# Filler matmuls on the tensor engine around the second half's mixer-output transposes, with a selectable PSUM bank

A Trainium2 kernel in raw Bass, reviewed for correctness before it was run.

## The reference

~~~python
import math
import jax, jax.numpy as jnp
from jax import lax
import numpy as np
D_MODEL = 1024
BATCH = 1
SEQ = 1024
DEPTH = 1
CHUNK = 64
D_MIX = D_MODEL
W_GROUP = D_MIX // 4
GMLP_GROUPS = 4
GMLP_DG = W_GROUP // GMLP_GROUPS
GMLP_CHUNK = 128
DSA_HEADS = 4
DSA_HEAD_DIM = W_GROUP // DSA_HEADS
IDX_HEADS = 8
IDX_DIM = 32
DSA_TOPK = 256
DSA_QBLK = 128
POOL_GROUPS = 4
POOL_DG = W_GROUP // POOL_GROUPS
POOL_WINDOWS = (2, 4, 8, 16)
SWA_HEADS = 4
SWA_KV_HEADS = 2
SWA_HEAD_DIM = W_GROUP // SWA_HEADS
SWA_WINDOW = 128
REL_BUCKETS = 32
REL_MAX_DIST = 1024
D_FF = 2816
CONV_WIDTH = 3
EPS = 1e-6
NEG_INF = -1e30
IN_WIDTHS = (2 * W_GROUP,
             W_GROUP, W_GROUP, W_GROUP,
             IDX_HEADS * IDX_DIM, IDX_DIM, IDX_HEADS,
             W_GROUP,
             W_GROUP,
             SWA_KV_HEADS * SWA_HEAD_DIM,
             SWA_KV_HEADS * SWA_HEAD_DIM)
N_IN = (2 * W_GROUP + 3 * W_GROUP + IDX_HEADS * IDX_DIM + IDX_DIM + IDX_HEADS
        + W_GROUP + W_GROUP + 2 * SWA_KV_HEADS * SWA_HEAD_DIM)
kernel_name = "hybrid_parallel_mixer_streaming_encoder"
def _rms(x):
    xf = x.astype(jnp.float32)
    return (xf * lax.rsqrt(jnp.mean(xf * xf, axis=-1, keepdims=True) + EPS)).astype(x.dtype)
def rms_norm(x, g):
    return _rms(x) * g
def rel_bucket(rel):
    nb = REL_BUCKETS // 2
    max_exact = nb // 2
    ret = jnp.where(rel > 0, nb, 0)
    n = jnp.abs(rel)
    nf = jnp.maximum(n, 1).astype(jnp.float32)
    large = max_exact + (jnp.log(nf / max_exact) / math.log(REL_MAX_DIST / max_exact)
                         * (nb - max_exact)).astype(jnp.int32)
    large = jnp.minimum(large, nb - 1)
    return ret + jnp.where(n < max_exact, n, large)
def gmlp_mixer(z, ws, bs):
    bsz, seq = z.shape[:2]
    z = jax.nn.gelu(z)
    u, vv = z[..., :W_GROUP], z[..., W_GROUP:]
    vf = vv.reshape(bsz, seq, GMLP_GROUPS, GMLP_DG).astype(jnp.float32)
    mu = vf.mean(-1, keepdims=True)
    var = jnp.mean((vf - mu) ** 2, axis=-1, keepdims=True)
    vn = ((vf - mu) * lax.rsqrt(var + EPS)).astype(z.dtype)
    vn = vn.reshape(bsz, seq // GMLP_CHUNK, GMLP_CHUNK, GMLP_GROUPS, GMLP_DG)
    pos_chunk = jnp.arange(GMLP_CHUNK) // CHUNK
    mask = pos_chunk[:, None] >= pos_chunk[None, :]
    s = jnp.einsum('gij,bnjgd->bnigd', jnp.where(mask, ws, 0), vn) + bs.T[:, :, None]
    return u * s.reshape(bsz, seq, W_GROUP)
def dsa_mixer(q, k, v, qi, ki, wi, rel_tab):
    bsz, seq = q.shape[:2]
    topk = min(DSA_TOPK, seq // 4)
    nblk = seq // DSA_QBLK
    key_chunk = jnp.arange(seq) // CHUNK
    def to_blocks(a):
        return jnp.moveaxis(a.reshape(bsz, nblk, DSA_QBLK, *a.shape[2:]), 1, 0)
    def one_block(args):
        qi_b, wi_b, q_b, blk = args
        qpos = blk * DSA_QBLK + jnp.arange(DSA_QBLK)
        qchunk = qpos // CHUNK
        admissible = key_chunk[None, :] <= qchunk[:, None]
        dots = jnp.einsum('bqhd,bsd->bqhs', qi_b, ki).astype(jnp.float32) * (IDX_DIM ** -0.5)
        score = jnp.einsum('bqh,bqhs->bqs', wi_b.astype(jnp.float32) * (IDX_HEADS ** -0.5),
                           jax.nn.relu(dots))
        score = jnp.where(admissible[None], score, -jnp.inf)
        _, idx = lax.top_k(score, topk)
        valid = (idx // CHUNK) <= qchunk[None, :, None]
        k_sel = jax.vmap(lambda a, i: a[i])(k, idx)
        v_sel = jax.vmap(lambda a, i: a[i])(v, idx)
        bias = rel_tab[rel_bucket(idx - qpos[None, :, None])]
        logits = (jnp.einsum('bqhd,bqkhd->bqhk', q_b, k_sel).astype(jnp.float32)
                  * (DSA_HEAD_DIM ** -0.5) + jnp.moveaxis(bias, -1, 2).astype(jnp.float32))
        logits = jnp.where(valid[:, :, None, :], logits, NEG_INF)
        p = jax.nn.softmax(logits, axis=-1)
        return jnp.einsum('bqhk,bqkhd->bqhd', p.astype(v.dtype), v_sel)
    outs = lax.map(one_block, (to_blocks(qi), to_blocks(wi), to_blocks(q), jnp.arange(nblk)))
    return jnp.moveaxis(outs, 0, 1).reshape(bsz, seq, DSA_HEADS * DSA_HEAD_DIM)
def pool_mixer(z, w, scale):
    bsz, seq = z.shape[:2]
    zf = z.astype(jnp.float32)
    cs = jnp.cumsum(zf, axis=1)
    count = jnp.arange(1, seq + 1, dtype=jnp.float32)[:, None]
    outs = []
    for g, win in enumerate(POOL_WINDOWS):
        sl = slice(g * POOL_DG, (g + 1) * POOL_DG)
        c_g = cs[..., sl]
        lower = jnp.pad(c_g, ((0, 0), (win, 0), (0, 0)))[:, :seq]
        outs.append((c_g - lower) / jnp.minimum(count, win) - zf[..., sl])
    pooled = jnp.concatenate(outs, axis=-1).astype(z.dtype).reshape(bsz, seq, POOL_GROUPS, POOL_DG)
    y = jnp.einsum('bsgc,gcd->bsgd', pooled, w).reshape(bsz, seq, W_GROUP)
    return y * scale
def _shift_chunks(a, s):
    if s == 0:
        return a
    pad = [(0, 0)] * a.ndim
    pad[1] = (s, 0)
    return jnp.pad(a, pad)[:, :a.shape[1]]
def swa_mixer(q, k, v, sinks, rel_tab):
    bsz, seq = q.shape[:2]
    nc = seq // CHUNK
    nband = SWA_WINDOW // CHUNK
    gq = SWA_HEADS // SWA_KV_HEADS
    qc = q.reshape(bsz, nc, CHUNK, SWA_KV_HEADS, gq, SWA_HEAD_DIM)
    kc = k.reshape(bsz, nc, CHUNK, SWA_KV_HEADS, SWA_HEAD_DIM)
    vc = v.reshape(bsz, nc, CHUNK, SWA_KV_HEADS, SWA_HEAD_DIM)
    kb = jnp.concatenate([_shift_chunks(kc, s) for s in range(nband - 1, -1, -1)], axis=2)
    vb = jnp.concatenate([_shift_chunks(vc, s) for s in range(nband - 1, -1, -1)], axis=2)
    i = jnp.arange(CHUNK)[:, None]
    j = jnp.arange(nband * CHUNK)[None, :]
    rel = j - (nband - 1) * CHUNK - i
    bias = jnp.moveaxis(rel_tab[rel_bucket(rel)], -1, 0).reshape(
        SWA_KV_HEADS, gq, CHUNK, nband * CHUNK).astype(jnp.float32)
    logits = (jnp.einsum('bnqkgd,bnjkd->bnkgqj', qc, kb).astype(jnp.float32)
              * (SWA_HEAD_DIM ** -0.5) + bias)
    key_chunk = jnp.arange(nc)[:, None] - (nband - 1) + (jnp.arange(nband * CHUNK) // CHUNK)[None, :]
    logits = jnp.where((key_chunk >= 0)[None, :, None, None, None, :], logits, NEG_INF)
    sink = sinks.astype(jnp.float32).reshape(SWA_KV_HEADS, gq)[:, :, None, None]
    m = jnp.maximum(logits.max(-1, keepdims=True), sink)
    e = jnp.exp(logits - m)
    p = e / (e.sum(-1, keepdims=True) + jnp.exp(sink - m))
    out = jnp.einsum('bnkgqj,bnjkd->bnqkgd', p.astype(v.dtype), vb)
    return out.reshape(bsz, seq, SWA_HEADS * SWA_HEAD_DIM)
def conv_glu(h, w_up, conv_w, conv_b, w_down):
    a, gate = jnp.split(h @ w_up, 2, axis=-1)
    a = lax.conv_general_dilated(a, conv_w[:, None, :], window_strides=(1,),
                                 padding=((CONV_WIDTH - 1, 0),),
                                 dimension_numbers=('NWC', 'WIO', 'NWC'),
                                 feature_group_count=D_FF) + conv_b
    return (jax.nn.gelu(a) * gate) @ w_down
def setup_inputs(seed: int = 0) -> dict:
    key = jax.random.key(seed)
    ks = jax.random.split(key, 20)
    def nrm(k, shape, s):
        return jax.random.normal(k, shape, jnp.float32) * s
    return {
        "x": nrm(ks[0], (BATCH, SEQ, D_MODEL), 1.0),
        "c": nrm(ks[1], (BATCH, D_MODEL), 1.0),
        "w_ada": nrm(ks[2], (DEPTH, D_MODEL, 6 * D_MODEL), 0.5 * D_MODEL ** -0.5),
        "b_ada": nrm(ks[3], (DEPTH, 6 * D_MODEL), 0.01),
        "norm1_g": 1.0 + nrm(ks[4], (DEPTH, D_MODEL), 0.02),
        "norm2_g": 1.0 + nrm(ks[5], (DEPTH, D_MODEL), 0.02),
        "w_in": nrm(ks[6], (DEPTH, D_MODEL, N_IN), D_MODEL ** -0.5),
        "gmlp_ws": nrm(ks[7], (DEPTH, GMLP_GROUPS, GMLP_CHUNK, GMLP_CHUNK), GMLP_CHUNK ** -0.5),
        "gmlp_bs": 1.0 + nrm(ks[8], (DEPTH, GMLP_GROUPS, GMLP_CHUNK), 0.02),
        "pool_w": nrm(ks[9], (DEPTH, POOL_GROUPS, POOL_DG, POOL_DG), POOL_DG ** -0.5),
        "pool_scale": 0.5 + nrm(ks[10], (DEPTH, W_GROUP), 0.1),
        "swa_sinks": nrm(ks[11], (DEPTH, SWA_HEADS), 0.5),
        "rel_bias": nrm(ks[12], (REL_BUCKETS, DSA_HEADS + SWA_HEADS), 0.5),
        "mix_out_g": 1.0 + nrm(ks[13], (DEPTH, D_MIX), 0.02),
        "w_out": nrm(ks[14], (DEPTH, D_MIX, D_MODEL), D_MIX ** -0.5),
        "ffn_w_up": nrm(ks[15], (DEPTH, D_MODEL, 2 * D_FF), D_MODEL ** -0.5),
        "ffn_conv_w": nrm(ks[16], (DEPTH, CONV_WIDTH, D_FF), CONV_WIDTH ** -0.5),
        "ffn_conv_b": nrm(ks[17], (DEPTH, D_FF), 0.01),
        "ffn_w_down": nrm(ks[18], (DEPTH, D_FF, D_MODEL), D_FF ** -0.5),
        "final_g": 1.0 + nrm(ks[19], (D_MODEL,), 0.02),
    }
def reference(x, c, w_ada, b_ada, norm1_g, norm2_g, w_in, gmlp_ws, gmlp_bs, pool_w, pool_scale,
              swa_sinks, rel_bias, mix_out_g, w_out, ffn_w_up, ffn_conv_w, ffn_conv_b, ffn_w_down,
              final_g):
    bsz, seq, _ = x.shape
    offs = np.cumsum(IN_WIDTHS)[:-1].tolist()
    cond = jax.nn.silu(c)
    for l in range(DEPTH):
        mod = cond @ w_ada[l] + b_ada[l]
        sh1, sc1, g1, sh2, sc2, g2 = [m[:, None, :] for m in jnp.split(mod, 6, axis=-1)]
        h = rms_norm(x, norm1_g[l]) * (1.0 + sc1) + sh1
        z = h @ w_in[l]
        za, zq, zk, zv, zqi, zki, zwi, zc, zdq, zdk, zdv = jnp.split(z, offs, axis=-1)
        ya = gmlp_mixer(za, gmlp_ws[l], gmlp_bs[l])
        yb = dsa_mixer(zq.reshape(bsz, seq, DSA_HEADS, DSA_HEAD_DIM),
                       zk.reshape(bsz, seq, DSA_HEADS, DSA_HEAD_DIM),
                       zv.reshape(bsz, seq, DSA_HEADS, DSA_HEAD_DIM),
                       zqi.reshape(bsz, seq, IDX_HEADS, IDX_DIM), zki, zwi,
                       rel_bias[:, :DSA_HEADS])
        yc = pool_mixer(zc, pool_w[l], pool_scale[l])
        yd = swa_mixer(zdq.reshape(bsz, seq, SWA_HEADS, SWA_HEAD_DIM),
                       zdk.reshape(bsz, seq, SWA_KV_HEADS, SWA_HEAD_DIM),
                       zdv.reshape(bsz, seq, SWA_KV_HEADS, SWA_HEAD_DIM),
                       swa_sinks[l], rel_bias[:, DSA_HEADS:])
        y = _rms(jnp.stack([ya, yb, yc, yd], axis=2)).reshape(bsz, seq, D_MIX) * mix_out_g[l]
        x = x + g1 * (y @ w_out[l])
        h = rms_norm(x, norm2_g[l]) * (1.0 + sc2) + sh2
        x = x + g2 * conv_glu(h, ffn_w_up[l], ffn_conv_w[l], ffn_conv_b[l], ffn_w_down[l])
    return rms_norm(x, final_g)
_drawn_inputs = setup_inputs
def setup_inputs(seed=0):
    import zlib
    import numpy as np
    out = dict(_drawn_inputs(seed))
    spreads = {}
    factors = {'b_ada': 3.544,
     'norm1_g': 5.956,
     'norm2_g': 8.0,
     'gmlp_bs': 8.0,
     'swa_sinks': 8.0,
     'mix_out_g': 8.0,
     'ffn_conv_b': 8.0,
     'final_g': 2.83}
    for name, (base, spread) in spreads.items():
        noise = np.random.default_rng([zlib.crc32(name.encode()), seed]).standard_normal(out[name].shape)
        drawn = base * np.exp(spread * noise) if base else spread * noise
        out[name] = __import__('jax').numpy.asarray(drawn.astype(out[name].dtype))
    for name, factor in factors.items():
        out[name] = (out[name] * factor).astype(out[name].dtype)
    return out
~~~

## The kernel before

This version passed the check below.

Parts that the change does not touch are left out, as marked.

~~~python
from contextlib import ExitStack
import numpy as np
import concourse.bass as bass
from concourse import mybir
F32 = mybir.dt.float32
F32R = mybir.dt.float32r
F16 = mybir.dt.float16
I32 = mybir.dt.int32
U8 = mybir.dt.uint8
ALU = mybir.AluOpType
ACT = mybir.ActivationFunctionType
AX = mybir.AxisListType.X
P = 128
D = 1024
S = 1024
KD = D // P
NBLK = S // P
HALF = 512
HB = HALF // P
W = 256
DFF = 2816
NF = DFF // P
GROUPS = (8, 8, 6)
EPS = 1e-6
NEG = -1e30
IDX_HEADS, IDX_DIM = 8, 32
HEADS, HD = 4, 64
TOPK = 256
ROUNDS = TOPK // 8
DROP_BLOCK = 2
DROP_ROUNDS = (3 * P - TOPK) // 8
NO_KEY = -3.0e38
TAKEN = -3.4e38
TAKEN_BELOW = -3.2e38
U_QI, U_KIWI, U_Q, U_K, U_V, U_C, U_DQ, U_DK, U_DV, U_A = 0, 2, 3, 5, 7, 9, 11, 13, 14, 15
N_IN = 19
N_OUT = KD
N_FFN = 2 * NF + len(GROUPS) * KD
N_HALF = N_OUT + N_FFN
N_UNITS = N_IN + N_HALF
WI_COL = 32
TOP_BLOCKS = range(2, NBLK)
LATE_BLOCKS = range(HB, NBLK)
SEARCHES = (range(4, 6), range(6, 8))
SEARCH_STEPS = 35
BASE = 16512
# ... lines 47 to 55 left out
def build(nc, a, out):
    with ExitStack() as ctx:
        def at(name, shape, offset):
            return nc.alloc_sbuf_tensor_at(name, shape, F32, offset=BASE + offset)
        def sem(name):
            return ctx.enter_context(nc.semaphore(name))
        RA, RB, RC, RD, RE, RG, RH = 0, 65536, 98304, 131072, 155648, 163840, 180736
        RM = RH + 24576
# ... lines 64 to 140 left out
        def small(name, shape):
# ... lines 142 to 144 left out
            return t
        ident = small("ident", [P, P])
        ws_t = small("ws_t", [P, 4, P])
        pool_s = small("pool_s", [P, W])
# ... lines 149 to 187 left out
        ps = ctx.enter_context(nc.psum_tensor("ps", [P, 8, 512], F32))
# ... lines 189 to 192 left out
        f_dram = nc.dram_tensor("f_dram", (8, S + P), F32, kind="Internal")
        bias_rows = bass.AP(tensor=f_dram, offset=0, ap=[[1, P], [S + P, HEADS], [1, HALF]])
        qi_dram = nc.dram_tensor("qi_dram", (2, IDX_HEADS, IDX_DIM, S), F32, kind="Internal")
        qk_dram = nc.dram_tensor("qk_dram", (2, 2 * HEADS, HD, S), F32, kind="Internal")
# ... lines 197 to 315 left out
        DOTS = dot_chunks()
# ... lines 317 to 330 left out
        N_SEQ = N_IN + 2 * N_HALF
        N_FIRST = 4
        DOT_UNIT = 5
        DOT_STEPS = len(DOTS) // IDX_HEADS
        FIN_BANKS = (4, 0)
        IDLE_BANK = 5
        FIRST_LATE = HEADS * HB
        U_POOL = 14
        GATE_BANKS = (2, 3, 6, 7)
        Y_BANKS = ((6, 7, 2, 3, 4, 5, 0, 1), (6, 7, 0, 1, 6, 7, 0, 1))
        Y_GROUPS = (0, 2, 3, 1)
        Y_ORDER = tuple(2 * m + i for m in Y_GROUPS for i in range(2))
        PAIRS = 2 * HB
        BEHIND = 2
        ADA_UNIT = 3
        EARLY = [b for b in TOP_BLOCKS if b not in LATE_BLOCKS]
        TOP_STEPS = N_IN - DOT_UNIT
# ... lines 348 to 373 left out
        def _(sp):
            sp.dma_start(cond[:], a["c"].partition_broadcast(P)).then_inc(c_loaded, 16)
            xs = a["x"].rearrange("(k p) s -> p k s", p=P)
            for i in range(4):
                sp.dma_start(x_sb[:, 2 * i:2 * i + 2], xs[:, 2 * i:2 * i + 2]).then_inc(x_loaded[i], 16)
                if i == 0:
                    sp.dma_start(rel[:], a["rel_bias"]).then_inc(rel_loaded, 16)
                    sp.dma_start(onehot[:], a["onehot"]).then_inc(rel_loaded, 16)
            for name, dst in (("b_ada", b_ada), ("norm_g", norm_g), ("ident", ident)):
                sp.dma_start(dst[:], a[name]).then_inc(first_params_loaded, 16)
            w = a["w"].rearrange("u p k c -> u p (k c)")
# ... lines 385 to 430 left out
            for b in range(2):
                sp.wait_ge(dsa_logits_ready, HEADS * (b + 1))
                load_queries(sp, b + 2)
            def loads(first, count, h):
                with sp.Fori(0, count // 2, 1) as i:
                    for j in range(2):
                        sp.wait_ge(w_lo_ready, first + j - 1 + 2 * i)
# ... lines 438 to 474 left out
        def _(pool):
# ... lines 476 to 574 left out
            for h in range(2):
                nb = half_base(h)
                def pairs(base, count):
                    with pool.Fori(0, count, 1) as i:
                        for j in (2, 3):
                            w_lo_unit((base + j) % 2, base + j + 1 + 2 * i)
# ... lines 581 to 592 left out
                for g, nf, nu, nd, f0 in group_bases(h):
                    F = 2 + NF * h + f0
# ... lines 595 to 617 left out
        def _(act):
# ... lines 619 to 646 left out
            act.activation(rms_x[:], ps[:, 4:6].rearrange("p b c -> p (b c)"), ACT.Copy).then_inc(rms_kept, 1)
            def split_tiles(t0, n0, count, tmp, hi_t, bias, after):
                for g in range(count):
                    act.wait_ge(norm_scaled, t0 + g + 1)
                    act.activation(r(hi_t(g)), tmp[:, g % 2], ACT.Identity, bias=bias(g)).then_inc(norm_hi, 1)
# ... lines 652 to 662 left out
            def relus(quad):
# ... lines 664 to 668 left out
                b = DOTS[i][0]
                if b + 2 < NBLK and DOTS[i + 1][0] != b:
                    stack_queries(b + 2)
            def pool_scale(row, sums, win):
# ... lines 673 to 800 left out
            for h in range(2):
                nb = half_base(h)
                def exps(i):
                    b = i // 2
                    for e in range(2):
                        hd = 2 * (i % 2) + e
                        I = HEADS * b + hd
# ... lines 808 to 928 left out
                J = 4 * KD * h
# ... lines 930 to 971 left out
                for g, nf, nu, nd, f0 in group_bases(h):
                    F = 2 + NF * h + f0
                    if (h, g) == (0, 2):
                        for f in range(nf):
                            I = FIRST_LATE + 2 * f
# ... lines 977 to 988 left out
                        for k in range(KD):
                            I = FIRST_LATE + 2 * nf + k
# ... lines 991 to 1027 left out
        def _(dve):
            def vlink(ins):
                link(dve, dve_chain, ins)
            def add_squares(n0, count, ring, acc):
                for n in range(n0, n0 + count):
                    dve.wait_ge(squares_ready, n + 1)
                    dve.tensor_tensor(acc, acc, ring[:, n % 2], ALU.add).then_inc(squares_added, 1)
# ... lines 1035 to 1085 left out
            dve.wait_ge(params_loaded, 16 * 8)
            def split_tiles(t0, n0, count, make, tmp, lo_t, shift):
                if n0:
                    dve.wait_ge(norm_lo, n0)
                make(0).then_inc(norm_scaled, 1)
                for g in range(count):
                    if g + 1 < count:
                        if g >= 1:
                            dve.wait_ge(norm_lo, n0 + g)
# ... lines 1095 to 1111 left out
            def accumulate(quad):
                for i in range(4 * quad, 4 * quad + 4):
# ... lines 1114 to 1119 left out
                    else:
                        dve.wait_ge(scores_added, i)
                        dve.scalar_tensor_tensor(out=dst, in0=ps[:, 4 + i % 4, 0:n], scalar=wgt, in1=dst,
                                                 op0=ALU.mult, op1=ALU.add).then_inc(scores_added, 1)
                if h == IDX_HEADS - 1 and k0 + n == P * (b + 1):
                    dve.wait_ge(scores_added, 4 * quad + 4)
                    vlink(dve.memset(score[0:64, SC[b] + P * (b + 1) - 64:SC[b] + P * (b + 1)], -NO_KEY if b == DROP_BLOCK else NO_KEY))
# ... lines 1127 to 1227 left out
            for step in range(TOP_STEPS):
                if step < DOT_STEPS:
# ... lines 1230 to 1232 left out
                    accumulate(2 * step + 1)
                while step and taken < early_done[step]:
                    early_round()
                if taken == ROUNDS and step + 1 < TOP_STEPS:
                    search_for(9.0)
            dve.wait_ge(keys_counted, counted)
# ... lines 1239 to 1301 left out
            for h in range(2):
                nb = half_base(h)
                x2 = x2_of[h]
                def soft(i):
# ... lines 1306 to 1311 left out
                    for e in range(2):
                        hd = 2 * (i % 2) + e
                        I = HEADS * b + hd
# ... lines 1315 to 1326 left out
                    for e in range(2):
                        hd = 2 * (i % 2) + e
                        I = HEADS * b + hd
# ... lines 1330 to 1367 left out
                def y_scales(groups, roots):
# ... lines 1369 to 1371 left out
                    for m_ in groups:
                        dve.tensor_tensor(diag_y[:, m_], ident[:].unsqueeze(1).to_broadcast([P, HB, P]),
                                          y_scale[:, 4 * m_:4 * m_ + 4].unsqueeze(2).to_broadcast([P, HB, P]),
                                          ALU.mult).then_inc(y_diag_ready, 1)
# ... lines 1376 to 1389 left out
                if h == 0:
                    for k in range(NBLK + BEHIND + 1):
# ... lines 1392 to 1402 left out
                        if k == 1:
                            pool_outputs(1)
                        if k >= BEHIND + 2 and k % 2 == 0:
                            early_out((k - BEHIND - 2) // 2)
                        if k < 2:
# ... lines 1408 to 1439 left out
                    if q is not None:
                        dve.wait_ge(squares_ready, q[0] + 1)
                        dve.wait_ge(squares_added, q[0])
                        dve.tensor_tensor(sum2[:], sum2[:], ps[:, sq + q[1]], ALU.add).then_inc(squares_added, 1)
                def column_loop(base, gate, q0):
                    if q0:
                        vlink(dve.memset(sum2[:], 0.0))
                    with dve.Fori(0, KD // 2, 1) as i:
                        for j in range(2):
                            column(base + j + 2 * i, x2[:, j + 2 * i], 2 + j, mod[:, bass.ds(gate + j + 2 * i, 1)],
                                   (q0 + j + 2 * i, j) if q0 else None)
                def columns_beside_search(base, gate, q0, us):
                    if q0:
                        vlink(dve.memset(sum2[:], 0.0))
                    for g in range(KD):
                        column(base + g, x2[:, g], 2 + g % 2, mod[:, gate + g:gate + g + 1],
                               (q0 + g, g % 2) if q0 else None)
                        search_for(us)
                dve.wait_ge(x2_loaded, 16 * (h + 1))
                if h == 0:
                    dve.wait_ge(norm_lo, n0 + KD)
                    dve.tensor_scalar(found_bound.bitcast(I32), kept[:].bitcast(I32), 0, None, ALU.bitwise_or).then_inc(state_back, 1)
                    dve.wait_ge(state_back, 1)
                    unread = unread_of[1]
                    columns_beside_search(nb, 2 * KD, s0 - KD, 2.0)
                else:
                    root(2)
                    vlink(dve.memset(sum2[:], 0.0))
                    for g in range(KD):
                        column(nb + g, x2[:, g], 2 + g % 2, mod[:, 2 * KD + g:2 * KD + g + 1], (s0 - KD + g, g % 2))
                        if g == 0:
                            dve.wait_ge(rms_spread, 3)
                        final_norm(0, g)
                root(1 + 2 * h)
                dve.wait_ge(rms_spread, 2 + 2 * h)
                split_tiles(N1 + KD * h, n0 + KD, KD,
                            lambda g: dve.scalar_tensor_tensor(out=h2_t_of[h][:, g % 2], in0=x2[:, g],
                                                               scalar=scale_g[:, 1, g:g + 1], in1=ps[:, 6],
                                                               op0=ALU.mult, op1=ALU.mult),
                            h2_t_of[h], lambda g: (h2_lo[:, g], h2_hi[:, g]),
                            lambda g: mod[:, 3 * KD + g:3 * KD + g + 1])
                def up(f, w_row, u, done, between=None):
                    dve.wait_ge(conv_in_ready, f + 1)
                    dve.scalar_tensor_tensor(out=ps[:, u], in0=conv_in[:, u, 1:HALF + 1],
                                             scalar=conv_w[:, w_row, 1:2], in1=ps[:, u],
                                             op0=ALU.mult, op1=ALU.add).then_inc(conv_tap_added, 1)
                    dve.wait_ge(conv_tap_added, f + 1)
                    dve.scalar_tensor_tensor(out=ps[:, u], in0=conv_in[:, u, 0:HALF],
                                             scalar=conv_w[:, w_row, 0:1], in1=ps[:, u],
                                             op0=ALU.mult, op1=ALU.add).then_inc(conv_done, 1)
                    if between:
                        between()
                    dve.wait_ge(gelu_ready, f + 1)
                    dve.wait_ge(unit_done, done)
                    dve.wait_ge(act_lo_ready, f - 1)
                    dve.tensor_tensor(act_f[:, u], conv_t[:, u], ps[:, 4 + u], ALU.mult).then_inc(act_ready, 1)
                for g, nf, nu, nd, f0 in group_bases(h):
                    F = 2 + NF * h + f0
                    if h == 1:
                        with dve.Fori(0, nf // 2, 1) as i:
                            for u in range(2):
                                up(F + u + 2 * i, f0 + u + 2 * i, u, nu + 2 + 2 * u + 4 * i)
                        column_loop(nd, 5 * KD, s0 if g == 2 else 0)
                        continue
                    if g < 2:
                        for f in range(nf):
                            up(F + f, f0 + f, f % 2, nu + 2 + 2 * f, lambda: search_for(2.2))
                            search_for(4.6)
                        columns_beside_search(nd, 5 * KD, 0, 3.6)
                        continue
                    for f in range(nf):
                        I = FIRST_LATE + 2 * f
                        late_soft(I)
                        if f in (3, 5):
                            late_out(HB + (f - 3) // 2)
                        up(F + f, f0 + f, f % 2, nu + 2 + 2 * f, lambda: late_soft(I + 1))
                    assert next(pieces, None) is None
                    vlink(dve.memset(sum2[:], 0.0))
                    for k in range(KD):
                        if k < 4:
                            late_soft(FIRST_LATE + 2 * nf + k)
                        if k in (2, 6):
                            late_out(NBLK - 2 + (k - 2) // 4)
                        column(nd + k, x2[:, k], k % 2, mod[:, 5 * KD + k:5 * KD + k + 1], (s0 + k, k % 2), sq_bank(0, 2))
                        if k == 6:
                            scale_late_rows((0, 1))
            root(4)
            dve.wait_ge(rms_spread, 5)
            for g in range(KD):
                final_norm(1, g)
        @block.tensor
        def _(pe):
            for signal in (halo_in, halo_out, conv_in_ready, conv_done, gelu_ready, act_ready, act_hi_ready, act_lo_ready, conv_tap_added):
                pe.sem_inc(signal, 2)
            pe.sem_inc(residual_added, 2)
            def turn_over(count):
                for _ in range(count):
                    pe.matmul(ps[:, IDLE_BANK, 0:P], ident[:], ident[:], start=True, stop=True)
            def over_features(m, count, bank, sums, blocks=HB):
                if m:
                    turn_over(8)
                row_sums(count, bank, sums, blocks)
                if m:
                    turn_over(3)
                spread(m, bank, blocks)
                if m in (1, 3):
                    turn_over(11)
            def row_sums(count, bank, sums, blocks=HB):
                pe.wait_ge(squares_added, count)
                for t in range(blocks):
                    mm = pe.matmul(ps[:, bank, t:t + 1], sums[:, P * t:P * t + P], ones[:, 0:1], start=True, stop=True)
                mm.then_inc(mean_square, 1)
            def spread(m, bank, blocks=HB):
                pe.wait_ge(root_inverted, m + 1)
                for t in range(blocks):
                    tr = pe.transpose(ps[:, bank + t // HB, P * (t % HB):P * (t % HB) + P],
                                      root_r[:, t:t + 1].to_broadcast([P, P]), ident[:])
                tr.then_inc(rms_spread, 1)
            pe.wait_ge(consts_set, 3)
            pe.wait_ge(rel_loaded, 32)
            for i in range(3):
                last = pe.matmul(ps[0:8, i, 0:384], rel[:], onehot[:, 384 * i:384 * i + 384], start=True, stop=True)
            last.then_inc(bias_row_made, 1)
            over_features(0, KD, 4, sum_x, NBLK)
            pe.wait_ge(bias_row_out, 1)
            def first_units():
                for kk in range(KD):
                    pe.wait_ge(norm_lo, kk + 1)
                    for n in range(N_FIRST):
                        if kk == 0:
                            pe.wait_ge(w_lo_ready, n + 1)
                        hi_t, lo_t = w_of(n)
                        for bank, xh, xl in in_parts(n):
                            pe.matmul(ps[:, bank], r(hi_t[:, kk]), r(xh(kk)), start=(kk == 0), stop=False)
                            pe.matmul(ps[:, bank], r(hi_t[:, kk]), r(xl(kk)), start=False, stop=False)
                        for bank, xh, xl in in_parts(n):
                            mm = pe.matmul(ps[:, bank], r(lo_t[:, kk]), r(xh(kk)), start=False, stop=(kk == KD - 1))
                        if kk == KD - 1:
                            mm.then_inc(unit_done, 1)
            def gemm(slot, nk, parts, ready, *waits, tiles=None, beside=None, first=None, order=None):
                hi_t, lo_t = first or (w_hi[:, slot], w_lo[:, slot])
                pe.wait_ge(w_lo_ready, ready)
                for signal, val in waits:
                    pe.wait_ge(signal, val)
                for i, kk in enumerate(order or range(nk)):
                    last_k = i == nk - 1
                    if tiles:
                        pe.wait_ge(*tiles(i))
                    for bank, xh, xl in parts:
                        pe.matmul(ps[:, bank], r(hi_t[:, kk]), r(xh(kk)), start=(i == 0), stop=False)
                        pe.matmul(ps[:, bank], r(hi_t[:, kk]), r(xl(kk)), start=False, stop=False)
                    for bank, xh, xl in parts:
                        mm = pe.matmul(ps[:, bank], r(lo_t[:, kk]), r(xh(kk)), start=False, stop=last_k)
                    if beside and not last_k:
                        beside(kk)
                mm.then_inc(unit_done, 1)
            def in_parts(n):
                return [(bank_of(n) + i,
                         lambda kk, i=i: h_hi[:, kk, HALF * i:HALF * i + HALF],
                         lambda kk, i=i: h_lo[:, kk, HALF * i:HALF * i + HALF]) for i in range(2)]
            def dot(i):
                if i == 0:
                    pe.wait_ge(wi_scaled, 2)
                    pe.wait_ge(ki_lo_ready, 1)
                b, k0, n, h = DOTS[i]
                if h == 0:
                    pe.wait_ge(qi_loaded[b % 2], 48 * (b // 2))
                if i >= 4:
                    pe.wait_ge(scores_added, i - 3)
                pe.matmul(ps[:, 4 + i % 4, 0:n], r(qi_st[:, b % 2, h]), r(ki_st[:, k0:k0 + n]),
                          start=True, stop=True).then_inc(dots_done, 1)
            def v_turn(g, src):
                if g >= 3:
                    pe.wait_ge(v_out, g - 2)
                for t in range(HB):
                    blk = HB * (g % 2) + t
                    tr = pe.transpose(ps[:, 4 + g % 3, P * t:P * t + P], src[:, P * blk:P * blk + P], ident[:])
                tr.then_inc(v_turned, 1)
            first_units()
            for n in range(N_FIRST, N_IN):
                if n == DOT_UNIT:
                    pe.wait_ge(unit_out, N_FIRST)
                    for b in TOP_BLOCKS:
                        mm = pe.matmul(ps[:, 6, 8 * (b - 2):8 * (b - 2) + 8], kiwi[:, P * b:P * b + P],
                                       ident[:, WI_COL:WI_COL + IDX_HEADS], start=True, stop=True)
                    mm.then_inc(wi_turned, 1)
                step = n - DOT_UNIT
                gemm(n % 2, KD, in_parts(n), n + 1, (unit_out, n - 3 if n < N_FIRST + 2 else n - 1),
                     *([(qi_lo_ready, n - 3)] if n < N_FIRST + 2 else []),
                     beside=(lambda kk: dot(IDX_HEADS * step + kk)) if 0 <= step < DOT_STEPS else None, first=w_of(n))
                if 0 <= step < DOT_STEPS:
                    dot(IDX_HEADS * step + KD - 1)
                if n == U_A:
# ... lines 1633 to 1640 left out
            def gate_turn(b):
                if b >= 2:
                    pe.wait_ge(gm_out, b - 1)
                for t in range(4):
                    tr = pe.transpose(ps[:, 4 + b % 2, P * t:P * t + P], za_t[:, t, P * b:P * b + P], ident[:])
                tr.then_inc(gm_turned, 1)
            def swa_logits(b):
# ... lines 1648 to 1650 left out
                for h in (0, 2, 1, 3):
                    rows = slice(64 * (h // 2), 64 * (h // 2) + 64)
                    mm = pe.matmul(ps[:, 2 + h // 2, 2 * P * (h % 2) + c0:2 * P * (h % 2) + 2 * P],
                                   dq[rows, h % 2, P * b:P * b + P], dk[rows, P * (b - 1) + c0:P * (b + 1)],
                                   start=True, stop=True)
                mm.then_inc(swa_logits_ready, 1)
            def swa_turn(b, j):
                pe.wait_ge(swa_exp, HEADS * b + 2 * j + 2)
                pe.wait_ge(swa_probs, 2 * b + j)
                for hh in range(2):
                    for c in ([1] if b == 0 else [0, 1]):
                        at_ = P * (2 * hh + c)
                        tr = pe.transpose(ps[:, 6, at_:at_ + P], logit[:, b % 2, 2 * j + hh, P * c:P * c + P], ident[:])
                tr.then_inc(swa_turned, 1)
            def swa_values(b):
# ... lines 1666 to 1675 left out
            def pooled(half):
# ... lines 1677 to 1681 left out
                for b in range(4 * half, 4 * half + 4):
                    for t in range(2):
                        at_ = W * (b % 2) + P * t
                        mm = pe.matmul(ps[:, (b // 2) % 2, at_:at_ + P], zc[t][:, 16 + P * b:16 + P * b + P],
                                       pool_w[:, t], start=True, stop=True)
                mm.then_inc(pool_done, 1)
            pe.wait_ge(unit_out, N_IN - 1)
            swa_logits(0)
            pe.wait_ge(unit_out, N_IN)
            for b in range(NBLK):
                gate_turn(b)
                if b == 3:
                    swa_logits(1)
            pe.wait_ge(v_out, 6)
            pe.wait_ge(gm_out, NBLK)
            def gating(g):
                if g == 0:
                    pe.wait_ge(consts_set, 4)
                    pe.wait_ge(swa_biased, NBLK)
                    pe.wait_ge(vn_ready, 1)
                if GATE_BANKS[g] == 6:
                    pe.wait_ge(swa_probs, 2 * NBLK)
                if GATE_BANKS[g] == 7:
                    pe.wait_ge(swa_out_ready, NBLK)
                pe.matmul(ps[:, GATE_BANKS[g]], ws_t[:, g], vn[:, :, 64 * g:64 * g + 64],
                          start=True, stop=True).then_inc(gate_done, 1)
            for h in range(2):
                def logits(i):
                    b, t = i // 2, i % 2
                    I = HEADS * b + 2 * t
                    n = P * (b + 1)
                    if I > 0:
                        pe.wait_ge(dsa_biased, I)
                    pe.wait_ge(k_loaded, 32)
                    pe.wait_ge(q_loaded[b % 2], 64 * (b // 2 + 1))
                    for e in range(2):
                        for part in range(2):
                            mm = pe.matmul(ps[:, 4 + e, 0:n], r(q_st[q_place(b)][:, part, 2 * t + e]),
                                           r(k_st[:, 2 * t + e, 0:n]), start=(part == 0), stop=(part == 1))
                        mm.then_inc(dsa_logits_ready, 1)
                def turn(i, e):
                    I = 2 * i + e
                    pe.wait_ge(dsa_exp, I + 1)
                    if I > 0:
                        pe.wait_ge(dsa_probs, I)
                    else:
                        pe.wait_ge(pool_out_ready, 2)
                    for t in range(i // 2 + 1):
                        tr = pe.transpose(ps[:, 1, P * t:P * t + P], logit4[:, I % 4, P * t:P * t + P], ident[:])
                    tr.then_inc(dsa_turned, 1)
                def values(i, e):
                    b, I = i // 2, 2 * i + e
                    hd = I % HEADS
                    pe.wait_ge(dsa_probs, I + 1)
                    if hd == 0 and b >= 1:
                        pe.wait_ge(dsa_out_ready, b)
                    for t in range(b + 1):
                        mm = pe.matmul(ps[:, 0, HD * hd:HD * hd + HD], p_t[:, e, t],
                                       v[:, t, HD * hd:HD * hd + HD], start=(t == 0), stop=(t == b))
                    mm.then_inc(dsa_product, 1)
                if h == 0:
                    for k in range(NBLK + BEHIND + 1):
                        d = k - BEHIND
                        if 1 <= k <= NBLK:
                            swa_values(k - 1)
                        if k < NBLK:
                            swa_turn(k, 0)
                        if k == 8:
                            gating(2)
                        if 0 <= d - 1 < PAIRS:
                            values(d - 1, 1)
                        if 0 <= d < PAIRS:
                            turn(d, 0)
                        if k == 8:
                            gating(3)
                        if k < NBLK:
                            swa_turn(k, 1)
                        if 0 <= d + 2 < PAIRS:
                            logits(d + 2)
                        if 0 <= d < PAIRS:
                            turn(d, 1)
                        if k + 2 < NBLK:
                            swa_logits(k + 2)
                        if 0 <= d < PAIRS:
                            values(d, 0)
                        if k < 2:
                            pooled(k)
                        if k == 7:
                            gating(0)
                            gating(1)
                n0, s0 = N1 + 16 * h, 2 * KD + 16 * h
                for i, g in enumerate(Y_ORDER):
                    if h == 0 and i == 0:
                        pe.wait_ge(gmlp_out, 4)
                    if h == 0 and i == 4:
                        pe.wait_ge(dsa_biased, FIRST_LATE)
                    if i == 6 or h == 1:
                        pe.wait_ge(dsa_out_ready, HB * (h + 1))
                    if h == 0:
                        pe.wait_ge(y_diag_ready, i // 2 + 1)
                    elif i < 4:
                        pe.wait_ge(y_scaled, i // 2 + 1)
                    else:
                        pe.wait_ge(y_scaled_act, i // 2 - 1)
                    if h == 1 and i in (2, 3):
                        pe.wait_ge(residual_added, 4 * KD - 1 + i)
                    if h == 1 and i >= 4:
                        pe.wait_ge(norm_lo, n0 + i - 3)
                    for t in range(4):
                        at_, rows = ps[:, Y_BANKS[h][i], P * t:P * t + P], y[:, HB * h + t, P * g:P * g + P]
                        if h == 0:
                            tr = pe.matmul(at_, rows, diag_y[:, i // 2, t], start=True, stop=True)
                        else:
                            tr = pe.transpose(at_, rows, ident[:])
                    tr.then_inc(y_turned, 1)
                def column_loop(base, J, nk, xh, xl, tiles=None, order=None):
                    with pe.Fori(0, KD // 2, 1) as i:
                        for j in range(2):
                            gemm((base + j) % 2, nk, [(2 + j, xh, xl)], base + j + 1 + 2 * i,
                                 (residual_added, J + j + 1 + 2 * i), tiles=tiles if j == 0 else None, order=order)
                nb = half_base(h)
                J = 4 * KD * h
                if h == 0:
                    pe.wait_ge(norm_lo, n0 + 4)
                    column_loop(nb, J, KD, lambda kk: y_hi[:, kk], lambda kk: y_lo[:, kk],
                                tiles=lambda kk: (norm_lo, n0 + kk + 1), order=Y_ORDER)
                else:
                    row_sums(3 * KD, FIN_BANKS[0], sum2)
                    for g in range(KD):
                        gemm((nb + g) % 2, KD, [(2 + g % 2, lambda kk: y_hi[:, kk], lambda kk: y_lo[:, kk])], nb + g + 1,
                             (residual_added, J + g + 1), tiles=(lambda kk: (norm_lo, n0 + kk + 1)) if g == 0 else None,
                             order=Y_ORDER)
                        if g == 0:
                            spread(2, FIN_BANKS[0])
                over_features(1 + 2 * h, s0, 6, sum2)
                def late_logits(I):
                    b, hd = I // HEADS, I % HEADS
                    n = P * (b + 1)
                    pe.wait_ge(dsa_biased, I)
                    if I == FIRST_LATE:
                        pe.wait_ge(residual_added, 2 + 3 * KD)
                    pe.wait_ge(q_loaded[b % 2], 64 * (b // 2 + 1))
                    for c in range(0, n, 512):
                        w_ = min(512, n - c)
                        for part in range(2):
                            mm = pe.matmul(ps[:, 2 + c // 512, 0:w_], r(q_st[q_place(b)][:, part, hd]),
                                           r(k_st[:, hd, c:c + w_]), start=(part == 0), stop=(part == 1))
                    mm.then_inc(dsa_logits_ready, 1)
                def late_turn(I, c):
                    b = I // HEADS
                    pe.wait_ge(dsa_exp, I + 1)
                    pe.wait_ge(dsa_probs, late_chunk(I, c))
                    for t in range(4 * c, min(4 * c + 4, b + 1)):
                        tr = pe.transpose(ps[:, 6, P * (t - 4 * c):P * (t - 4 * c) + P], logit_late[:, I % 3, P * t:P * t + P],
                                          ident[:])
                    tr.then_inc(dsa_turned, 1)
                def late_values(I, c):
                    b, hd = I // HEADS, I % HEADS
                    pe.wait_ge(dsa_probs, late_chunk(I, c) + 1)
                    if hd == 0 and c == 0:
                        pe.wait_ge(dsa_out_ready, b)
                    for t in range(4 * c, min(4 * c + 4, b + 1)):
                        mm = pe.matmul(ps[:, 7, HD * hd:HD * hd + HD], p_late[:, c, t - 4 * c], v[:, t, HD * hd:HD * hd + HD],
                                       start=(t == 0), stop=(t == b))
                    mm.then_inc(late_valued, 1)
                def first_up(nu, F):
                    pe.wait_ge(w_lo_ready, nu + 2)
                    pe.wait_ge(act_ready, F - 1)
                    if h == 1:
                        pe.wait_ge(final_ready, KD)
                    for kk in range(KD):
                        pe.wait_ge(norm_lo, n0 + KD + kk + 1)
                        for j, bank in enumerate((0, 4)):
                            pe.matmul(ps[:, bank], r(up_hi[:, j, kk]), r(h2_hi[:, kk]), start=(kk == 0), stop=False)
                            pe.matmul(ps[:, bank], r(up_hi[:, j, kk]), r(h2_lo[:, kk]), start=False, stop=False)
                            mm = pe.matmul(ps[:, bank], r(up_lo[j][:, kk]), r(h2_hi[:, kk]), start=False, stop=(kk == KD - 1))
                            if kk == KD - 1:
                                mm.then_inc(unit_done, 1)
                def beside_unit(k, kk):
                    I = FIRST_LATE + k
                    if kk == 0 and k < FIRST_LATE:
                        late_logits(I)
                    if kk == 1 and 3 <= k < FIRST_LATE + 3:
                        late_values(I - 3, 1)
                    if kk == 3 and 2 <= k < FIRST_LATE + 2:
                        late_turn(I - 2, 0)
                    if kk == (5 if k < 12 else 4) and 2 <= k < FIRST_LATE + 2:
                        late_turn(I - 2, 1)
                def after_unit(k):
                    if 2 <= k < FIRST_LATE + 2:
                        late_values(FIRST_LATE + k - 2, 0)
                for g, nf, nu, nd, f0 in group_bases(h):
                    F = 2 + NF * h + f0
                    if (h, g) == (0, 2):
# ... lines 1876 to 1950 left out
def kernel(x, c, w_ada, b_ada, norm1_g, norm2_g, w_in, gmlp_ws, gmlp_bs, pool_w, pool_scale,
# ... lines 1952 to 1957 left out
    arrays = {
# ... lines 1959 to 1965 left out
        "gm_b": np.asarray(gmlp_bs)[0].T,
        "ident": np.eye(P, dtype=np.float32),
        "ws_t": np.asarray(gmlp_ws)[0].transpose(2, 0, 1),
        "pool_w": pool_blocks(np.asarray(pool_w)[0]),
# ... lines 1970 to 1980 left out
    ins = {n: nc.dram_tensor(f"in_{n}", v.shape, F32, kind="ExternalInput").ap() for n, v in arrays.items()}
    out = nc.dram_tensor("out", (D, S), F32, kind="ExternalOutput").ap()
# ... lines 1983 to 1986 left out
~~~

## The change

The second half's mixer output is turned feature-major in pairs of tiles, and the tensor engine stalls before each of the first three pairs while the rows are still being scaled. The change fills those stalls with five identity matmuls each, so that the array stays active and its clock is not throttled before the output projection. `turn_over` gains a bank argument, and these fillers write PSUM bank 3 instead of the usual idle bank. Nothing reads the filler results.

~~~diff
--- before.py
+++ after.py
@@ -1531,11 +1531,11 @@
         def _(pe):
             for signal in (halo_in, halo_out, conv_in_ready, conv_done, gelu_ready, act_ready, act_hi_ready, act_lo_ready, conv_tap_added):
                 pe.sem_inc(signal, 2)
             pe.sem_inc(residual_added, 2)
-            def turn_over(count):
+            def turn_over(count, bank=IDLE_BANK):
                 for _ in range(count):
-                    pe.matmul(ps[:, IDLE_BANK, 0:P], ident[:], ident[:], start=True, stop=True)
+                    pe.matmul(ps[:, bank, 0:P], ident[:], ident[:], start=True, stop=True)
             def over_features(m, count, bank, sums, blocks=HB):
                 if m:
                     turn_over(8)
                 row_sums(count, bank, sums, blocks)
@@ -1776,8 +1776,10 @@
                     if h == 0 and i == 4:
                         pe.wait_ge(dsa_biased, FIRST_LATE)
                     if i == 6 or h == 1:
                         pe.wait_ge(dsa_out_ready, HB * (h + 1))
+                    if h == 1 and i in (0, 2, 4):
+                        turn_over(5, 3)
                     if h == 0:
                         pe.wait_ge(y_diag_ready, i // 2 + 1)
                     elif i < 4:
                         pe.wait_ge(y_scaled, i // 2 + 1)
~~~

## The check

The check is the build for the chip, then a run in the instruction-level simulator with its race detector on. The run must end, and the outputs must be finite and agree with the reference within bounds. The ways it can end:

A. it passes
B. a data race: two accesses to the same memory (SBUF, PSUM or DRAM) that nothing orders, a PSUM bank conflict among them
C. a semaphore race: a wait that different increments can meet, or an increment or clear that is not ordered with a wait and can change what the wait sees
D. deadlock or hang: instructions wait on each other for ever, whether the build finds the cycle, the simulator stops, or the run times out
E. NaN or inf turns up in an output or on the way
F. wrong values: finite, but they differ from the reference by more than the check allows
G. a read of memory that was never written or still holds another tile's data, or an access out of bounds
H. the build refuses the kernel: no space, an operand or instruction that the hardware rules do not allow, or a check of the builder such as low-precision accumulation
I. the chip stops the program with an error

## The review, before the run

The change adds 15 matmuls in all: five each at i = 0, 2 and 4, only for h == 1. Each writes `ps[:, 3, 0:128]` from `ident`. No semaphore is incremented and no wait is added or removed. The questions are who else touches bank 3 in that window and what orders it.

**Earlier users of bank 3.** During group (0, 2), `late_logits` writes `ps[:, 2 + c // 512, 0:w_]`. Here n = 640 to 1024, so bank 3 is used for all 16 late heads, the last being I = 31. `late_soft` then consumes the logits on the vector engine and signals `dsa_biased`.
- The fillers at i = 0 follow `pe.wait_ge(dsa_out_ready, HB * (h + 1))`, which is 8. Block 7's output needs `late_values(31, ...)`, hence the probabilities, the exponentials and the biased logits.
- The tensor engine also waited for `dsa_exp` 32 itself in `late_turn(31, ...)`.
- The last bank 3 read of that phase is therefore ordered before the first filler.

**Residual columns.** In (0, 2) the vector engine calls `column(nd + k, x2[:, k], k % 2, ...)`, so those products sit in banks 0 and 1. The waits `residual_added` >= 33 and 34 at i = 2 and 3, guarding `Y_BANKS[1][2:4]` = (0, 1), agree: 2 + 4·8 = 34. Earlier groups used banks 2 and 3 for columns, and they were drained before the late logits took those banks.

**Squares, the least trusted place.** The squares of column 7 may still be in flight at i = 0, because `squares_added` >= 24 is only awaited later in `row_sums(3 * KD, ...)`. Their bank is `sq_bank(0, 2) + 1`, and that function's body is not shown.
- A base of 2 would race with the fillers. It would already have failed before the change, though. Late logits continue through unit 15, which is down column 3, so squares of columns 0 to 2 would share banks 2 and 3 with logits that do not wait for them.
- A base of 6 meets the late transposes and values. A base of 0 meets the column products.
- That leaves banks 4 and 5, free once the gate products are consumed. It also explains why these fillers avoid `IDLE_BANK = 5`.

**Later users.** The h == 1 transposes use banks 6, 7, 0, 1 twice. `row_sums` and `spread(2, ...)` use bank 4. The next bank 3 user is the projection gemm for g = 1, on the same engine and later in program order. Its first matmul has `start=True`. The Trainium skill's PSUM page says a first matmul clears the accumulate bits over its bank and quadrants and overwrites, so the filler cannot leak into the sum. The fillers open and close their own group, and no group is open in bank 3 then.

**Collisions.** The same page makes concurrent access by two engines to one bank and quadrant an error. In this window the vector and scalar engines read banks 0 and 1 (residuals, then tiles), 4 and 5 (squares), and 6 and 7. A hidden scratch write into bank 3 by the row statistics is the remaining unknown, and nothing shown suggests one.

**Semaphores and progress.** The fillers hold no wait and signal nothing, so counts of `y_turned`, `norm_lo` and `residual_added` are unchanged. They cannot close a cycle.

**Existing callers.** `turn_over(8)`, `turn_over(3)` and `turn_over(11)` take the default bank 5 as before. The `bank` parameter of `over_features` is not passed through, so m = 1 and 3 still avoid bank 6.

**Operands.** `ident` is [128, 128] fp32, loaded long before and used by every transpose. The 128 fp32 output columns fit one bank, and consecutive identical writes already occur in the default form. No uninitialised read arises.

**Numerics.** No value that is read depends on the fillers.

Chances: A 0.90, B 0.06, C 0.005, D 0.005, E 0.005, F 0.01, G 0.005, H 0.005, I 0.005.

Forecast: A.

## The result

The version passed the check. It also gave the right result on a Trainium2 chip.

## An earlier try

An earlier version of this change failed with a data race:

~~~text
PsumBankConflict: PSUM bank conflict (core 0): Activation WRITE(ps) and the earlier PE WRITE(ps) both use PSUM bank 5, partitions 0-31, and nothing orders them: the earlier instruction is PE instruction #3485 and engine Activation is only synchronized with PE instructions through #3467. Two engines may not access one 2048-byte PSUM bank within the same 32-partition quadrant at the same time, reads included and whether or not their bytes overlap (here partitions 0-127 on PE and 0-127 on Activation): the bank is one single-ported RAM per partition and the hardware does not arbitrate. On trn2 the NEFF runs to completion and NRT reports TRAINIUM_NC_ERROR_TYPE_PSUM_COLLISION (NRT_EXEC_COMPLETED_WITH_ERR, code 1004), a colliding read can return corrupted data and a colliding Activation or DVE write is mostly dropped; measured for every pairing of a PE write, an Activation read or write and a DVE read or write in one block, clean across quadrants and across banks. Order the two with a semaphore wait, or put them on different banks. (neuron-cc's scheduler fences such pairs, in a pass concourse does not run; Tile serializes the accesses to each PSUM bank.)
[cut]
~~~

From that version to this one:

~~~diff
--- before.py
+++ after.py
@@ -1526,21 +1526,21 @@
             root(4)
             dve.wait_ge(rms_spread, 5)
             for g in range(KD):
                 final_norm(1, g)
         @block.tensor
         def _(pe):
             for signal in (halo_in, halo_out, conv_in_ready, conv_done, gelu_ready, act_ready, act_hi_ready, act_lo_ready, conv_tap_added):
                 pe.sem_inc(signal, 2)
             pe.sem_inc(residual_added, 2)
-            def turn_over(count):
+            def turn_over(count, bank=IDLE_BANK):
                 for _ in range(count):
-                    pe.matmul(ps[:, IDLE_BANK, 0:P], ident[:], ident[:], start=True, stop=True)
+                    pe.matmul(ps[:, bank, 0:P], ident[:], ident[:], start=True, stop=True)
             def over_features(m, count, bank, sums, blocks=HB):
                 if m:
                     turn_over(8)
                 row_sums(count, bank, sums, blocks)
                 if m:
                     turn_over(3)
                 spread(m, bank, blocks)
                 if m in (1, 3):
                     turn_over(11)
@@ -1772,19 +1772,19 @@
                 n0, s0 = N1 + 16 * h, 2 * KD + 16 * h
                 for i, g in enumerate(Y_ORDER):
                     if h == 0 and i == 0:
                         pe.wait_ge(gmlp_out, 4)
                     if h == 0 and i == 4:
                         pe.wait_ge(dsa_biased, FIRST_LATE)
                     if i == 6 or h == 1:
                         pe.wait_ge(dsa_out_ready, HB * (h + 1))
                     if h == 1 and i in (0, 2, 4):
-                        turn_over(5)
+                        turn_over(5, 3)
                     if h == 0:
                         pe.wait_ge(y_diag_ready, i // 2 + 1)
                     elif i < 4:
                         pe.wait_ge(y_scaled, i // 2 + 1)
                     else:
                         pe.wait_ge(y_scaled_act, i // 2 - 1)
                     if h == 1 and i in (2, 3):
                         pe.wait_ge(residual_added, 4 * KD - 1 + i)
                     if h == 1 and i >= 4:
~~~

## Which parts matter

Each of these was run through the same check:

- the change without its part at lines 1780 to 1780 (from `if h == 0:`) of the kernel before: passed the check

## Why

**Earlier try.** It decides the main question. The same fillers stood at the same place as `turn_over(5)`, so they wrote the default `IDLE_BANK = 5`. The checker named "Activation WRITE(ps) and the earlier PE WRITE(ps)", both on PSUM bank 5, with the PE write at #3485 and Activation synchronized only through #3467. The passing version differs only in the bank, `turn_over(5, 3)`.

A filler carries no `then_inc`. Another engine learns that it has finished only from a later increment on the tensor engine, such as `tr.then_inc(y_turned, 1)`. A filler is therefore safe only in a bank that nobody else touches from the last ordered use until such a later increment is awaited. The earlier try shows that bank 5 is not such a bank here.

**Bank 3, before the fillers.**
- `late_logits` writes `ps[:, 2 + c // 512, 0:w_]`, so bank 3 holds the upper columns of the late logits.
- On the vector engine, `late_soft(FIRST_LATE + 2 * nf + k)` reaches head 16 + 12 + 3 = 31 at k = 3. `late_out` for block 7 comes at k = 6.
- The filler at i = 0 follows `pe.wait_ge(dsa_out_ready, HB * (h + 1))`, which is 8.
- The tensor engine had also passed `pe.wait_ge(dsa_exp, I + 1)` with I = 31 in `late_turn`.
- The down columns of group (0, 2) use bank `k % 2`, so they stay in banks 0 and 1.

**Bank 3, after the fillers.** The h == 1 transposes use `(6, 7, 0, 1, 6, 7, 0, 1)`, and `row_sums` and `spread(2, FIN_BANKS[0])` use bank 4. The next use of bank 3 shown is the projection column g = 1, on the same engine and later in program order. Its first matmul has `start=(i == 0)`. The Trainium skill's page on PSUM says such a matmul clears the written-bits of the bank and overwrites, so the identity data cannot enter the sum. That `gemm` ends with an increment of `unit_done` for its readers; the wait inside `column` is in the part left out.

**Progress and counts.** The fillers wait on nothing and signal nothing, so no count changes. The other `turn_over` calls keep the default bank.

**Part left out.** Without the inserted call the kernel also passed. Adding the `bank` parameter alone is harmless. The versions with no fillers here and with these fillers in bank 3 both pass, so the earlier race came from the placement and bank of the new fillers.

**Small slips.** Dropping the argument gives the race above. Placing the same fillers inside the projection of column g = 1 would spoil an open group in bank 3 (not run). By that page the filler clears the bits of the whole bank, so in columns 128 to 511 the group's next matmul would overwrite the partial sum. In columns 0 to 127 the filler replaces the partial sum with the identity product and sets the bits again, so the next matmul would add to that.

**Not settled.** The message does not say which Activation instruction wrote bank 5. The squares of the last down column fit: `sq_bank(0, 2)` is the bank base handed to `column`, and the tensor engine awaits `squares_added` for that column only later, in `row_sums(3 * KD, ...)`. The body of `sq_bank` is left out, so this is an inference. The gain in time is not shown either.

## On a chip

The chip gave the right result, so correctness is settled for the run made. Neither result shows whether five fillers per gap keep the array's clock up: the Trainium skill's page on the tensor engine ties that to a free-running activity window of about 3.4 µs, and no timing is shown.

## The review in hindsight

The forecast was right. The deciding step was asking who owns bank 3 from the last late logits to the projection column g = 1, and closing both ends with `dsa_out_ready` at 8 and with program order on the tensor engine.

The elimination over the squares' bank was also strong. It ruled out bases 2, 6 and 0, arrived at "banks 4 and 5", and added that this "explains why these fillers avoid `IDLE_BANK = 5`". The earlier try failed on exactly bank 5 with an Activation write, which agrees with that reasoning though it does not prove the instruction was a square.

There is one small flaw. The collision paragraph says the vector and scalar engines "read" the listed banks, with banks 4 and 5 for squares. The message shows Activation writing bank 5. The ownership argument stands either way, since the checker counts reads and writes alike.

## What to carry to other kernels

A dummy matmul whose result nobody reads is still a PSUM write, and it needs columns that hold nothing still to be read, in a bank that no other engine touches in the same quadrants in that window, unless a semaphore orders the two. A bank that is idle at one call site may be busy at another, so check a default scratch bank again for each new call. If the filler carries no increment, other engines are ordered after it only through a later increment of the same engine, and that increment has to sit on an engine instruction such as a matmul, on a drain, or behind a wait or drain that covers the filler, since a bare sequencer increment is not a completion signal. Check also that no accumulation group is open in the chosen bank, since a start matmul clears the written-bits there.
